# A change to a kernel

A Trainium2 kernel in raw Bass. Each change is traced through the code before it is run; then its result is given, and at the end why.

## The inputs

From the reference program:

~~~python
D_MODEL = 1024
BATCH = 1
SEQ = 512
DEPTH = 2
GRID_W = 64
CTX_LEN = 256
ROPE_BASE = 10000.0
Q_BLOCK = 128
EPS = 1e-6
MLA_HEADS = D_MODEL // 128
MLA_NOPE = 64
MLA_ROPE = 32
MLA_QK = MLA_NOPE + MLA_ROPE
MLA_V = 64
Q_LORA = 3 * D_MODEL // 8
KV_LORA = D_MODEL // 4
MLA_IN = Q_LORA + KV_LORA + MLA_ROPE
CONV_CH = D_MODEL // 2
CONV_K = 31
EVEN_IN = MLA_IN + 2 * CONV_CH
EVEN_OUT = MLA_HEADS * MLA_V + CONV_CH
RW_N = 64
RW_HEADS = D_MODEL // 128
RW_DIM = RW_HEADS * RW_N
DECAY_LORA = 64
ICLR_LORA = 64
GATE_LORA = 128
SHIFT_K = 3
RW_IN = 3 * RW_DIM + 2 * DECAY_LORA + 2 * ICLR_LORA + GATE_LORA
GN_EPS = 64e-5
NA_HEADS = D_MODEL // 128
NA_DIM = 64
WIN_H = 8
WIN_W = 16
NA_IN = 3 * NA_HEADS * NA_DIM
ODD_IN = RW_IN + NA_IN
ODD_OUT = RW_DIM + NA_HEADS * NA_DIM
N_EXPERTS = 16
D_EXPERT = D_MODEL
EC_FACTOR = 2
N_HEADS = 16
HEAD_DIM = D_MODEL // N_HEADS
HD = N_HEADS * HEAD_DIM
ROT_DIM = HEAD_DIM // 4
ROPE_THETA = 500000.0
N_KV_GROUPS = 2
CMP_LEN = 32
def setup_inputs(seed=0):
    out = dict(first_inputs(seed))
    for name, value in second_inputs(seed + 1).items():
        if name != "x":
            out[name + "_2"] = value
    return out
def setup_inputs(seed=0):
    import zlib
    import numpy as np
    out = dict(_drawn_inputs(seed))
    spreads = {}
    factors = {'norm1_g': 3.21,
     'mla_q_norm': 8.0,
     'mla_kv_norm': 7.194,
     'mla_q_g': 8.0,
     'mla_k_g': 8.0,
     'cv_dw_b': 5.405,
     'cv_ln_g': 4.174,
     'cv_ln_b': 8.0,
     'rw_w2': 4.635,
     'rw_k_k': 4.117,
     'rw_k_a': 3.308,
     'rw_r_k': 2.944,
     'rw_gn_g': 5.622,
     'rw_gn_b': 8.0,
     'na_q_g': 8.0,
     'na_k_g': 8.0,
     'na_rpb': 6.93,
     'a_norm_2': 4.938,
     'a_b_f_2': 2.942,
     'a_q_gain_2': 8.0,
     'a_k_gain_2': 7.623,
     'kv_norm_2': 8.0,
     'kc_pe_2': 8.0,
     'vc_pe_2': 63.198,
     'kc_gain_2': 8.0,
     'ks_gain_2': 8.0,
     'kw_gain_2': 8.0,
     'b_norm_2': 8.0,
     'b_b_gate_2': 49.39,
     'b_q_gain_2': 8.0,
     'f_norm_2': 2.744,
     'f_conv_b_2': 5.716}
    for name, (base, spread) in spreads.items():
        noise = np.random.default_rng([zlib.crc32(name.encode()), seed]).standard_normal(out[name].shape)
        drawn = base * np.exp(spread * noise) if base else spread * noise
        out[name] = __import__('jax').numpy.asarray(drawn.astype(out[name].dtype))
    for name, factor in factors.items():
        out[name] = (out[name] * factor).astype(out[name].dtype)
    return out
~~~

## The kernel

This version passes the check below. Parts that the changes do not touch are left out, as marked.

~~~python
from collections import namedtuple
from contextlib import ExitStack
import concourse.bass as bass
import numpy as np
from concourse import mybir
F32 = mybir.dt.float32
F32R = mybir.dt.float32r
I32 = mybir.dt.int32
ALU = mybir.AluOpType
ACT = mybir.ActivationFunctionType
AX_X = mybir.AxisListType.X
P = 128
D = 1024
KD = D // P
SEQ = 512
# ... lines 16 to 18 left out
NT = LT + CT
TOK = SEQ + CTX
# ... lines 21 to 41 left out
    def sem(self, name):
        s = self.nc.alloc_semaphore(f"{name}_{Stage.turn}", num=self.next)
        self.next += 1
        self.sems.append(s)
        return s
# ... lines 47 to 55 left out
        self.eng, self.sem, self.n = eng, sem, 0
# ... lines 57 to 63 left out
        block = st.block()
        @block.sync
        def _(sp):
            for dst, src in pairs:
                sp.dma_start(dst, src).then_inc(landed, 16)
            if mod is not None:
                mod.load_first(sp)
            sp.wait_ge(landed, 16 * len(pairs))
        @block.scalar
        def _(act):
            for dst, src in ahead:
                act.dma_start(dst, src).then_inc(ahead_landed, 16)
def modulation(nc, cT, padded, select4, ada_w, ada_b, modT, ident, first=(), rest=()):
    W, HK, NL, G = 512, 2, 8, 32
# ... lines 78 to 85 left out
        mod = st.sb("mod", [2, NCH * D])
# ... lines 87 to 102 left out
        block = st.block()
# ... lines 104 to 118 left out
        def _(act):
            act.wait_ge(zeroed, 1)
            act.wait_ge(first_landed, 16 * len(first))
            nc.scalar.activation(padded[:, :, 0:2], cT, ACT.Silu).then_inc(silu_ready, 1)
            for n in range(NCH):
                act.wait_ge(used, STEPS * (n + 1))
                if n >= 2:
                    act.wait_ge(summed, PER * (n - 1))
                nc.scalar.activation(sums[:, n % 2, :], ps[n % 2][:, :], ACT.Copy).then_inc(sums_kept, 1)
# ... lines 128 to 191 left out
    def __init__(self, nc, ctx, mods, groups, before, sums=None, per=4):
        self.nc, self.before, self.mods, self.per = nc, before, mods, per
# ... lines 194 to 307 left out
        block = st.block()
        @block.sync
        def _(sp):
            if first:
                mod.load_first(sp)
            if early is not None:
                early.load_first(sp)
            if mod is not None:
                mod.sync(sp, chunks)
                mod.store(sp, chunks)
# ... lines 318 to 386 left out
        def _(pool):
            for u, (first, count, gain, shift, k) in enumerate(units if shifted else ()):
                pool.wait_ge(kept, u + 1)
                nc.gpsimd.tensor_scalar(lowT[:, k, first * P:(first + count) * P], part[:, u % 4, 0:count * P],
                                        shift[:, k:k + 1], None, ALU.add).then_inc(low_ready, 1)
# ... lines 392 to 422 left out
    before = [sum(len(units(p)) for p in pieces[:c]) for c in range(len(pieces) + 1)]
# ... lines 424 to 437 left out
        block = st.block()
        @block.sync
        def _(sp):
            for c, (job, a, b) in enumerate(pieces):
                if early is not None and c < RING:
                    continue
                if c >= RING:
                    sp.wait_ge(split, c - RING + 1)
                sp.dma_start(land[:, c % RING, :, 0:b - a], wv[:, :, job[1] + a:job[1] + b]).then_inc(landed[c % RING], 16)
            if mod is not None:
                mod.load_first(sp)
        @block.gpsimd
        def _(pool):
            for k in range(len(low_landed)):
                pool.dma_start(hl[:, k, :], low_from[:, k, :]).then_inc(low_landed[k], 16)
            for dst, src in beside:
                pool.dma_start(dst, src).then_inc(beside_done, 16)
            if beside:
                pool.wait_ge(beside_done, 16 * len(beside))
# ... lines 457 to 539 left out
def normed_linear(nc, x, segments, h, w, jobs, ident, heads=(), RING=3, beside=(), early=None, arrived=None, guest=None,
                  conv=None):
    hh, hl = h
    PW, NB, HK, HD = 256, 4, KD // 2, 64
# ... lines 544 to 557 left out
    before = [sum(len(units(p)) for p in pieces[:c]) for c in range(len(pieces) + 1)]
    with Stage(nc) as st:
# ... lines 560 to 587 left out
        block = st.block()
        @block.sync
        def _(sp):
            for c, (job, a, b) in enumerate(pieces):
                if early is not None and c < RING:
                    continue
                if c >= RING:
                    sp.wait_ge(split, c - RING + 1)
                sp.dma_start(land[:, c % RING, :, 0:b - a], wv[:, :, job[1] + a:job[1] + b]).then_inc(landed[c % RING], 16)
                if guest is not None and c == RING - 1:
                    guest.load(sp)
        @block.gpsimd
        def _(pool):
            if conv is not None:
                conv.clear(pool)
# ... lines 603 to 620 left out
        def _(pe):
            def turn_tile(i):
                pe.wait_ge(normed, i + 1)
                for half in range(2):
                    if i >= 2:
                        pe.wait_ge(rows_split if not shifted else moved, 2 * (i - 2) + half + 1)
                    for k in range(HK):
                        kk = half * HK + k
                        mm = nc.tensor.transpose(tp[i % 2 * 2 + half][:, k, :], xn[:, i % 2, kk * P:(kk + 1) * P],
# ... lines 630 to 666 left out
        def _(act):
# ... lines 668 to 685 left out
            def rows_hi_part(i):
# ... lines 687 to 689 left out
                for half in range(2):
# ... lines 691 to 696 left out
                    for k in range(HK):
                        kk = half * HK + k
                        ins = nc.scalar.activation(hh[:, kk, cols], tp[i % 2 * 2 + half][:, k, :], ACT.Copy,
                                                   scale=gain[:, kk:kk + 1])
# ... lines 701 to 737 left out
        def _(dve):
# ... lines 739 to 757 left out
            def rows_lo_part(i):
# ... lines 759 to 761 left out
                for half in range(2):
                    ks = slice(half * HK, (half + 1) * HK)
                    src = tp[i % 2 * 2 + half]
                    if shift is not None:
# ... lines 766 to 768 left out
                        for k in range(HK):
                            kk = half * HK + k
                            ins = nc.vector.tensor_scalar(part[:, half, k, :], src[:, k, :], gain[:, kk:kk + 1],
                                                          shift[:, kk:kk + 1], ALU.mult, ALU.add)
# ... lines 773 to 777 left out
                    for k in range(HK):
                        kk = half * HK + k
                        ins = nc.vector.scalar_tensor_tensor(out=hl[:, kk, cols], in0=src[:, k, :],
                                                             scalar=gain[:, kk:kk + 1], in1=hh[:, kk, cols].bitcast(F32),
# ... lines 782 to 824 left out
            if guest is not None:
                guest.clear(chain)
# ... lines 827 to 872 left out
def product_norm(nc, parts, w, x, early, bufs, gain, nT, ffn, side):
    (oh, ol), (hh, hl) = parts, nT
    wh, wl, xn, row = bufs
    HK, NL, NC = KD // 2, 2, 4
# ... lines 877 to 891 left out
        block = st.block()
        @block.sync
        def _(sp):
            for c in range(NL, NC):
                c0, g = chunks[c]
                sp.wait_ge(split, HK + c - NL)
                sp.dma_start(land[:, c % NL, :, :], wv[g][:, :, c0:c0 + 512]).then_inc(landed[c % NL], 16)
            sp.dma_start(row, gain.partition_broadcast(P)).then_inc(row_landed, 16)
            ffn.early.load_first(sp)
            if side is not None:
                side.load_first(sp)
# ... lines 903 to 1055 left out
        block = st.block()
        @block.sync
        def _(sp):
            if mod is not None:
                mod.sync(sp, pieces)
                mod.store(sp, pieces)
        @block.tensor
        def _(pe):
            if mod is not None:
                mod.tensor(pe, pieces, mod_ps)
        @block.gpsimd
        def _(pool):
            for i, t in enumerate(tiles):
                pool.wait_ge(normed, i + 1)
                nc.gpsimd.tensor_tensor(z[:, t], z[:, t], gain.unsqueeze(1).broadcast_to([P, heads, dim]), ALU.mult) \
                    .then_inc(gained, 1)
            pool.wait_ge(gained, n)
        @block.scalar
        def _(act):
            if pre:
                act.wait_ge(assembled, 1)
            for i, t in enumerate(tiles):
                nc.scalar.activation(sq[:, i], z[:, t], ACT.Square).then_inc(squared, 1)
            act.wait_ge(mean_ready, 1)
            nc.scalar.activation(rt[:, :, :], ss[:, :, :], ACT.Sqrt).then_inc(root_ready, 1)
            if mod is not None:
                mod.scalar(act, pieces, mod_ps)
# ... lines 1083 to 1131 left out
        block = st.block()
        @block.sync
        def _(sp):
            if early is not None and rows is not None:
                early.load_first(sp)
            if rows is not None:
                sp.wait_ge(*rows)
            with nc.allow_non_contiguous_dma("rows to columns"):
                for dst, src in beside:
                    sp.dma_start(dst, src).then_inc(beside_landed, 16)
            if early is not None and rows is None:
                early.load_first(sp)
            if beside:
                sp.wait_ge(beside_landed, 16 * len(beside))
        @block.tensor
        def _(pe):
            for u, (srcs, dst, eng) in enumerate(jobs):
                if u >= 4:
                    pe.wait_ge(kept, u - 3)
                c = 0
                for s in srcs:
                    r, m = s.shape[0], s.shape[1]
                    mm = nc.tensor.transpose(ps[u % 4][0:m, c:c + r], s, ident[0:r, 0:r])
                    c += r
                mm.then_inc(turned, 1)
        @block.scalar
        def _(act):
            for u, (srcs, dst, _) in enumerate(jobs if split else ()):
                act.wait_ge(turned, u + 1)
                m, c = srcs[0].shape[1], sum(s.shape[0] for s in srcs)
                nc.scalar.activation(dst[0], ps[u % 4][0:m, 0:c], ACT.Copy).then_inc(hi_ready, 1)
        @block.vector
        def _(dve):
            for u, (srcs, dst, eng) in enumerate(jobs):
                dve.wait_ge(turned, u + 1)
                m, c = srcs[0].shape[1], sum(s.shape[0] for s in srcs)
                src = ps[u % 4][0:m, 0:c]
                if split:
                    dve.wait_ge(hi_ready, u + 1)
                    nc.vector.tensor_tensor(dst[1], src, dst[0].bitcast(F32), ALU.subtract).then_inc(kept, 1)
                elif eng is None:
                    nc.vector.tensor_copy(dst, src).then_inc(kept, 1)
                else:
                    eng(dst, src).then_inc(kept, 1)
# ... lines 1176 to 1183 left out
        block = st.block()
        @block.sync
        def _(sp):
            for dst, src in ahead:
                sp.dma_start(dst, src).then_inc(ahead_landed, 16)
        @block.gpsimd
        def _(pool):
            for u, (src, _, _) in enumerate(jobs):
                n = src.shape[1]
                if u >= 4:
                    pool.wait_ge(turned, u - 3)
                nc.gpsimd.tensor_copy(dup[u % 4][:, 0:n], src.unsqueeze(2).broadcast_to([P, n, 2, 64])) \
                    .then_inc(doubled, 1)
        @block.tensor
        def _(pe):
            for u, (src, _, _) in enumerate(jobs):
                pe.wait_ge(doubled, u + 1)
                if u >= 4:
                    pe.wait_ge(kept, u - 3)
                for i in range(src.shape[1]):
                    mm = nc.tensor.transpose(ps[u % 4][:, i * P:(i + 1) * P],
                                             dup[u % 4][:, i].rearrange("p y d -> p (y d)"), ident)
                mm.then_inc(turned, 1)
        @block.scalar
        def _(act):
            for u, (src, hi, _) in enumerate(jobs):
                act.wait_ge(turned, u + 1)
                nc.scalar.activation(hi, ps[u % 4][:, 0:src.shape[1] * P], ACT.Copy).then_inc(hi_ready, 1)
        @block.vector
        def _(dve):
            for u, (src, hi, lo) in enumerate(jobs):
                c = src.shape[1] * P
                dve.wait_ge(hi_ready, u + 1)
                if lo is None:
                    nc.vector.tensor_tensor(hi[64:P], ps[u % 4][64:P, 0:c], hi[64:P].bitcast(F32), ALU.subtract) \
                        .then_inc(kept, 1)
                else:
                    nc.vector.tensor_tensor(lo, ps[u % 4][:, 0:c], hi.bitcast(F32), ALU.subtract).then_inc(kept, 1)
# ... lines 1222 to 1266 left out
        block = st.block()
        @block.sync
        def _(sp):
            if early is not None:
                early.load_first(sp)
# ... lines 1272 to 1347 left out
        def _(pool):
            nc.gpsimd.memset(one[:, :], 1.0).then_inc(one_set, 1)
            pool.wait_ge(one_set, 1)
            for i, u in enumerate(units):
                p = pr[:, i % SB, 0:u[1]]
                pool.wait_ge(inv, i + 1)
                gate = one[:, :] if u[4] is None else u[4]
                nc.gpsimd.tensor_scalar(p, p, ri[:, i % SM:i % SM + 1], gate, ALU.mult, ALU.mult).then_inc(normed, 1)
# ... lines 1356 to 1402 left out
def vector_steps(nc, steps):
    with Stage(nc) as st:
        chained = st.sem("chained")
        block = st.block()
        @block.vector
        def _(dve):
            steps(Chain(dve, chained))
# ... lines 1410 to 1420 left out
        for _ in range(min(n, self.left())):
# ... lines 1422 to 1435 left out
class ConvBeside:
# ... lines 1437 to 1440 left out
    def enter(self, st):
        self.cleared, self.gated = st.sem("padding_cleared"), st.sem("gates_ready")
    def clear(self, pool):
        self.nc.gpsimd.memset(self.hp, 0.0).then_inc(self.cleared, 1)
# ... lines 1445 to 1450 left out
    def keep_gate(self, f0):
        def keep(ps, chain, f, r):
            if f0 + f == 0 and r[0] == 0:
                chain.eng.wait_ge(self.cleared, 1)
# ... lines 1455 to 1472 left out
def conv_norm(nc, acc, outT, gain, bias, ident, copy, early, loads):
    W = 4 * P
    with Stage(nc) as st:
# ... lines 1476 to 1490 left out
        block = st.block()
        @block.sync
        def _(sp):
            early.load_first(sp)
            sp.wait_ge(turned, NT)
            for dst, src in loads:
                sp.dma_start(dst, src).then_inc(gates_landed, 16)
            sp.wait_ge(gates_landed, 16 * len(loads))
        @block.gpsimd
        def _(pool):
            nc.gpsimd.tensor_copy(*copy).then_inc(moved, 1)
            pool.wait_ge(moved, 1)
        @block.tensor
        def _(pe):
            for t in range(NT):
                for c in range(4):
                    mm = nc.tensor.transpose(rows[t][:, c * P:(c + 1) * P], acc(c, t * P, (t + 1) * P), ident)
                mm.then_inc(turned, 1)
            for t in range(NT):
                pe.wait_ge(normed, t + 1)
                if t >= 2:
                    pe.wait_ge(kept, t - 1)
                for k in range(4):
                    mm = nc.tensor.transpose(cols[t % 2][:, k, :], xn[:, t % 3, k * P:(k + 1) * P], ident)
                mm.then_inc(back, 1)
        @block.scalar
        def _(act):
            act.wait_ge(var_ready, 1)
            nc.scalar.activation(rt[:, :], rt[:, :], ACT.Sqrt).then_inc(root_ready, 1)
            for t in range(NT):
                act.wait_ge(back, t + 1)
                for k in range(4):
                    ins = nc.scalar.activation(outT[:, k, t * P:(t + 1) * P], cols[t % 2][:, k, :], ACT.Silu,
                                               bias=bias[:, k:k + 1], scale=gain[:, k:k + 1])
                ins.then_inc(kept, 1)
# ... lines 1526 to 1550 left out
        block = st.block()
        @block.vector
        def _(dve):
            for row in range(2):
                nc.vector.scalar_tensor_tensor(out=gm[:, row, :], in0=modT[:, part, :, row], scalar=plus, in1=g,
                                               op0=ALU.add, op1=ALU.mult)
class RowGains:
    def __init__(self, nc, ctx, d, i, rows, mod_dram):
# ... lines 1559 to 1562 left out
        self.loads = [(self.hid[:, :], d["norm2_g"][i].partition_broadcast(P))]
        for r in range(rows):
            self.loads.append((self.gain[:, r, :], mod_dram[r, 4 * D:5 * D].partition_broadcast(P)))
            self.loads.append((self.shift[:, r, :], mod_dram[r, 3 * D:4 * D].partition_broadcast(P)))
# ... lines 1567 to 1570 left out
def mixture(nc, d, i, x, nt, mod_dram, cst, gains, arrived, landed, loaded):
    ident = cst["ident"]
    w1, w3, w2 = d["moe_w1"][i], d["moe_w3"][i], d["moe_w2"][i]
# ... lines 1574 to 1578 left out
    HK, QK = KD // 2, KD // 4
    LW, CW = D // 2, D // 4
    W = LW + (CW if CR else 0)
    order = [(w, 0, q) for w in (w1, w3) for q in range(4)]
    for e in range(1, E):
        order += [(w1, e, q) for q in range(4)] + [(w3, e, q) for q in range(4)] + [(w2, e - 1, q) for q in range(4)]
    order += [(w2, E - 1, q) for q in range(4)]
# ... lines 1586 to 1591 left out
    lat_rows = sum_dram.rearrange("t (n d) -> (t n) d", d=LW)
    ctx_rows = sum_dram.rearrange("t (n d) -> (t n) d", d=CW)
    with Stage(nc) as st:
# ... lines 1595 to 1624 left out
        py = st.ps("down_ps", [P, D])
# ... lines 1626 to 1650 left out
        block = st.block()
        before = list(loaded)
# ... lines 1653 to 1657 left out
        def _(sp):
# ... lines 1659 to 1671 left out
            for n in range(2):
                sp.dma_start(g2r[n * 64:(n + 1) * 64, 0:LW],
                             mod_dram[0, 5 * D + n * LW:5 * D + (n + 1) * LW].partition_broadcast(64)).then_inc(g2_landed, 16)
            for n in range(4 if CR else 0):
                sp.dma_start(g2r[n * 32:(n + 1) * 32, LW:W],
# ... lines 1677 to 1689 left out
        def _(pool):
# ... lines 1691 to 1704 left out
            for e in range(E):
# ... lines 1706 to 1711 left out
                scatter(e, 0, lat_rows, slice(0, LW))
                if CR:
                    scatter(e, 1, ctx_rows, slice(LW, W))
        @block.tensor
        def _(pe):
# ... lines 1717 to 1756 left out
            def turn_rows(e):
                pe.wait_ge(gathered[e % 2], 16 * (e // 2 + 1))
                for half in range(2):
                    for kk in range(HK):
                        k = half * HK + kk
                        c = k // QK * QK * P + k % QK
                        mm = nc.tensor.transpose(misc[half][:, kk * R:(kk + 1) * R], rows[e % 2][:, c:c + QK * P - 1:QK],
                                                 ident[0:R, 0:R])
                    mm.then_inc(rows_turned, 1)
            def latent_part(out, v, g):
# ... lines 1767 to 1769 left out
                for kk in range(QK):
                    k = q * QK + kk
                    for n in range(2):
                        mm = nc.tensor.matmul(out[n * 64:(n + 1) * 64, 0:LW], v[:, k, 0:LR],
                                              land[c][:, kk, n * LW:(n + 1) * LW], start=(k == 0), stop=(k == KD - 1),
# ... lines 1775 to 1777 left out
            def context_part(out, v, g):
                c = g % NL
                q = order[g][2]
                for kk in range(QK):
                    k = q * QK + kk
                    for n in range(4):
                        mm = nc.tensor.matmul(out[n * 32:(n + 1) * 32, LW:W], v[:, k, LR:R],
                                              land[c][:, kk, n * CW:(n + 1) * CW], start=(k == 0), stop=(k == KD - 1),
# ... lines 1786 to 1794 left out
            def turn_hidden(e):
                pe.wait_ge(hid_ready, e + 1)
                for part in range(NS):
                    for j in range(LW // P if part == 0 else CW // P):
                        c = part * LW + j // QK * QK * P + j % QK
# ... lines 1800 to 1870 left out
        def _(dve):
# ... lines 1872 to 1884 left out
            def rows_out(e, used_up):
# ... lines 1886 to 1888 left out
                for part, cols in ((0, slice(0, LW)), (1, slice(LW, W)))[0:NS]:
# ... lines 1890 to 1941 left out
QL, KVL, RD, DQ = 384, 256, 32, 96
CONV = 512
def even_layer(nc, d, x, modT, gates, cst, mod_dram, ahead, next_loads):
    ident = cst["ident"]
    seg = lambda g: [(0, LT, g, None), (LT, CT, g, None)]
    with ExitStack() as ctx:
# ... lines 1948 to 1951 left out
        with ExitStack() as c1:
            conv_rest = sb("conv_rest", [P, CTX + TOK], c1)
            gm = sb("gm1_0", [P, 2, KD], c1)
            U = sb("mla_in", [P, NT, QL + KVL + RD], c1)
# ... lines 1956 to 1969 left out
            with nc.sbuf_tensor("h1T_0", [P, KD, TOK], F32R) as hT, nc.sbuf_tensor("h1T_low_0", [P, KD, TOK], F32R) as hl:
                def keepU(c0):
                    return lambda ps, chain, t, a, b: nc.vector.tensor_copy(U[:, t, c0 + a:c0 + b], ps)
# ... lines 1973 to 1989 left out
            with ExitStack() as c2:
# ... lines 1991 to 1995 left out
                norm_turn(nc, U, QL, cq[0], seg(cst["q_norm"]), ident, lowT=cq[1], early=uq,
                          mod=mod, chunks=range(2), first=True, taps=taps)
                norm_turn(nc, U[:, :, QL:QL + KVL], KVL, ckv[0], seg(cst["kv_norm"]), ident, lowT=ckv[1], early=ukv,
# ... lines 1999 to 2011 left out
            def assemble(chain):
                last = nc.vector.tensor_copy(Z[:, :, :, 0:64].rearrange("p t h d -> p (t h) d"),
                                             V[:, :, :, 0:64].rearrange("p t h d -> p (t h) d"))
                for t in tiles:
                    last = nc.vector.tensor_copy(Z[:, t, :, 64:DQ], U[:, t, QL + KVL:].unsqueeze(1)
# ... lines 2017 to 2034 left out
        add_gated(nc, catT, KD, d["ev_w_out"], x, list(range(NT)), lambda t: gates[:, 0 if t < LT else 1, :], gains.loads,
# ... lines 2036 to 2067 left out
def wkv_direction(nc, back, LW, CC, AD, U, kk, V, YT, BS, S, em, etm, mid, spare, spare2, cst):
# ... lines 2069 to 2084 left out
    with Stage(nc) as st:
# ... lines 2086 to 2110 left out
        block = st.block()
# ... lines 2112 to 2122 left out
        def _(pool):
# ... lines 2124 to 2133 left out
            def key_rates(s):
# ... lines 2135 to 2139 left out
                chain(tt(Bt[:, :, :], sl(kk, order[s]), sl(AD, order[s]), ALU.mult))
            def scaled(s):
                r = U[:, 0:4, order[s]:order[s] + RC]
# ... lines 2143 to 2209 left out
        def _(dve):
# ... lines 2211 to 2213 left out
            def decay_sums(s):
# ... lines 2215 to 2217 left out
                tt(e1[:, :, :], sl(CC, c0), perk(mid[:, :, c0 // RC]), ALU.subtract).then_inc(sm["e1_ready"], 1)
                dve.wait_ge(sm["e1_ready"], s + 1)
                tt(At[s % 2][:, :, :], e1[:, :, :], sl(LW, c0), ALU.subtract).then_inc(sm["e2_ready"], 1)
            def effective_keys(s):
# ... lines 2222 to 2224 left out
                chain(stt(out=ke[:, :, :], in0=sl(AD, c0), scalar=1.0, in1=perk(cst["k_a"]), op0=ALU.subtract,
                          op1=ALU.mult))
                stt(out=ke[:, :, :], in0=ke[:, :, :], scalar=1.0, in1=U[:, 4:8, c0:c0 + RC], op0=ALU.add, op1=ALU.mult) \
                    .then_inc(sm["k_eff_ready"], 1)
            def scaled_queries(s):
                A = At[s % 2]
                dve.wait_ge(sm["exp2"], s + 1)
                stt(out=A[:, :, :], in0=sl(kk, order[s]), scalar=-1.0, in1=A[:, :, :], op0=ALU.mult, op1=ALU.mult) \
# ... lines 2233 to 2244 left out
            def scaled_state(s):
                c = order[s] // RC
                for p0 in (0, 64):
                    ins = tt(S0[s % 2][p0:p0 + 64, :, p0:p0 + 64], S[p0:p0 + 64, :, :],
                             em[p0:p0 + 64, :, c].unsqueeze(2).broadcast_to([64, 4, 64]), ALU.mult)
                ins.then_inc(sm["s0_ready"], 1)
            def new_state(s):
                c = order[s] // RC
                dve.wait_ge(sm["state_done"], s + 1)
                for p0 in (0, 64):
                    ins = tt(S[p0:p0 + 64, :, :], S0[s % 2][p0:p0 + 64, :, p0:p0 + 64],
# ... lines 2256 to 2258 left out
                chain(tt(S, S, etm[:, :, c].unsqueeze(2).broadcast_to([P, 4, 64]), ALU.mult))
            def output_rows(s):
                c0 = order[s]
                dve.wait_ge(sm["y_done"], lats[s] + 1)
                tt(sl(YT, c0), sl(YT, c0), yp, ALU.add).then_inc(sm["y_read"], 1)
# ... lines 2264 to 2320 left out
        def _(pe):
# ... lines 2322 to 2461 left out
                                if n < LC - 1 or hb == co:
                                    mm(bx[g][hb, cols], Pm[g][hb, q, :], X[g][hb, q, :], start=True, stop=True,
                                       skip_group_check=True)
                                ins = mm(bz[g][o, cols], X[g][hb, q, :], Pm[g][hb, q, :], start=True, stop=True,
                                         skip_group_check=True)
                        ins.then_inc(sm["xz_done"], 1)
                    side(s, n)
                side(s, LV - 1)
                for g in range(2):
                    pe.wait_ge(sm["z_kept"], 2 * LC * s + 2 * LC - 2 + g + 1)
                    for q in range(4):
                        ins = mm(bp[g][co, q * B:(q + 1) * B], Lb[g][ro, q, :], Z[s % 2][g][ro, q, ro], start=True,
                                 stop=True, skip_group_check=True)
                    ins.then_inc(sm["prod_done"], 1)
# ... lines 2476 to 2482 stand in the diff
        keepm = st.sb("keep", [P, TOK])
        LW2 = st.sb("difference", [P, TOK])
        tot = st.sb("total", [P, 4, NCHUNK])
        ps = [st.ps(f"lora_ps{i}", [P, 512]) for i in range(4)]
        summed = st.sem("summed")
        kept = st.sem("kept")
        sums = st.sem("sums_ready")
        chained = st.sem("chained")
        block = st.block()
        units = [(q, j, r) for q in range(2) for j in range(4) for r in ((0, SEQ), (SEQ, TOK))]
        chunks = range(2)
        mod_ps = [st.ps(f"ada_ps{i}", [P, 512]) for i in range(4)]
        @block.sync
        def _(sp):
            mod.load_first(sp)
# ... lines 2498 to 2503 stand in the diff
                if u >= 4:
                    pe.wait_ge(kept, u - 3)
                nc.tensor.matmul(ps[u % 4][:, 0:b - a], (w2, a2)[q][p0:p0 + 64, j * P:(j + 1) * P],
                                 T[p0:p0 + 64, q, a:b], start=True, stop=True).then_inc(summed, 1)
                if u == 7:
                    mod.partial(pe, 0, mod_ps)
            mod.total(pe, 0, mod_ps)
            mod.partial(pe, 1, mod_ps)
            mod.total(pe, 1, mod_ps)
        @block.scalar
        def _(act):
            for u, (q, j, (a, b)) in enumerate(units):
                act.wait_ge(summed, u + 1)
                nc.scalar.activation((LW, AD)[q][:, j, a:b], ps[u % 4][:, 0:b - a], ACT.Sigmoid,
                                     bias=cst[("w0", "a0")[q]][:, dr, j:j + 1]).then_inc(kept, 1)
# ... lines 2519 to 2521 left out
            nc.scalar.activation(em[:, :, :], mid[:, :, :], ACT.Exp)
            nc.scalar.activation(etm[:, :, :], tot[:, :, :], ACT.Exp)
# ... lines 2524 to 2527 left out
        def _(dve):
# ... lines 2529 to 2531 left out
            chain(nc.vector.memset(keepm[:, :], 1.0))
            chain(nc.vector.memset(km[:, :, 0:1], 0.0))
            for j in range(4):
                dve.wait_ge(kept, 2 * j + 2)
                chain(nc.vector.tensor_scalar(LW[:, j, :], LW[:, j, :], -DECAY, None, ALU.mult))
                chain(nc.vector.tensor_tensor_scan(CC[:, j, :], keepm[:, :], LW[:, j, :], 0.0, ALU.mult, ALU.add))
                if back:
                    nc.vector.tensor_copy(tot[:, j, :], by(CC)[:, j, :, RC - 1])
                    chain(nc.vector.tensor_tensor(LW2[:, :], LW[:, j, :], CC[:, j, :], ALU.subtract))
                    last = nc.vector.tensor_tensor(by(CC)[:, j], LW2[:, :].rearrange("p (c t) -> p c t", t=RC),
                                                   tot[:, j, :].unsqueeze(2).broadcast_to([P, NCHUNK, RC]), ALU.add)
                    chain(last)
            m, e = (RC // 2, 0) if back else (RC // 2 - 1, RC - 1)
# ... lines 2545 to 2551 stand in the diff
        eps = st.sb("eps", [P, 1])
        ps = [st.ps(f"norm_ps{i}", [P, 512]) for i in range(4)]
        eps_ready = st.sem("eps_ready")
        squared = st.sem("squared")
        summed = st.sem("summed")
        root = st.sem("root_ready")
        keyed = st.sem("keys_ready")
        chained = st.sem("chained")
        landed = st.sem("landed")
        chunks = range(4)
        mod_ps = [st.ps(f"ada_ps{i}", [P, 512]) for i in range(4)]
        block = st.block()
        units = [(j, r) for j in range(4) for r in ((0, SEQ), (SEQ, TOK))]
        @block.sync
        def _(sp):
            for dst, src in loads:
                sp.dma_start(dst, src).then_inc(landed, 16)
            mod.sync(sp, chunks)
# ... lines 2570 to 2575 stand in the diff
                nc.scalar.activation(kk[:, j, :], U[:, 4 + j, :], ACT.Copy, scale=cst["k_k"][:, j:j + 1]).then_inc(keyed, 1)
                act.wait_ge(keyed, j + 1)
                nc.scalar.activation(sq[:, j, :], kk[:, j, :], ACT.Square).then_inc(squared, 1)
                if j == 1:
                    mod.keep_partial(act, 0, mod_ps)
            act.wait_ge(eps_ready, 1)
            for u, (j, (a, b)) in enumerate(units):
                act.wait_ge(summed, u + 1)
                nc.scalar.activation(inv[:, j, a:b], ps[u % 4][:, 0:b - a], ACT.Sqrt, bias=eps[:, :]).then_inc(root, 1)
            mod.keep_total(act, 0, mod_ps)
            mod.keep_partial(act, 1, mod_ps)
            nc.scalar.activation(T[:, 0, :], T[:, 0, :], ACT.Tanh)
            nc.scalar.activation(T[:, 2, :], T[:, 2, :], ACT.Sigmoid)
            for c in chunks[2:]:
# ... lines 2590 to 2606 left out
        def _(dve):
            chain = Chain(dve, chained)
            nc.vector.memset(eps[:, :], 1e-12).then_inc(eps_ready, 1)
            for j in range(4):
                dve.wait_ge(root, 2 * j + 2)
                chain(nc.vector.reciprocal(inv[:, j, :], inv[:, j, :]))
                chain(nc.vector.tensor_tensor(kk[:, j, :], kk[:, j, :], inv[:, j, :], ALU.mult))
GN_EPS = 64e-5
def group_norm_gate(nc, YT, BS, VT, v_kept, T, g2, cst, catT, g2_dram, loads, landed, early):
    with Stage(nc) as st:
# ... lines 2617 to 2627 left out
        block = st.block()
        @block.sync
        def _(sp):
            sp.dma_start(VT, v_kept).then_inc(v_landed, 16)
            sp.dma_start(g2, g2_dram).then_inc(g2_landed, 16)
            for dst, src in loads:
                sp.dma_start(dst, src).then_inc(landed, 16)
            early.load_first(sp)
        @block.tensor
        def _(pe):
# ... lines 2638 to 2643 left out
            for j in range(4):
                pe.wait_ge(added, j + 1)
                spread(pm[j][:, :], YT[:, j, :], mean_summed)
# ... lines 2647 to 2650 left out
            for j in range(4):
                pe.wait_ge(centred, j + 1)
                nc.tensor.matmul(pm[j][:, :], g2[:, j * P:(j + 1) * P], T[:, 2, 0:SEQ], start=True, stop=True) \
                    .then_inc(gate_summed, 1)
        @block.gpsimd
        def _(pool):
            for j in range(4):
                pool.wait_ge(bonus_ready, j + 1)
                nc.gpsimd.tensor_tensor(YT[:, j, :], YT[:, j, :], sq[:, j, :], ALU.add).then_inc(added, 1)
            pool.wait_ge(added, 4)
        @block.scalar
        def _(act):
            for j in range(4):
                nc.scalar.activation(inv[:, j, :], BS[:, j, :], ACT.Copy, scale=cst["r_k"][:, j:j + 1]).then_inc(rated, 1)
            for j in range(4):
                act.wait_ge(centred, j + 1)
                nc.scalar.activation(sq[:, j, :], YT[:, j, :], ACT.Square).then_inc(squared, 1)
# ... lines 2668 to 2671 left out
            for j in range(4):
                act.wait_ge(scaled, j + 1)
                nc.scalar.activation(YT[:, j, :], YT[:, j, :], ACT.Identity, scale=cst["gn_g"][:, j:j + 1],
                                     bias=cst["gn_b"][:, j:j + 1]).then_inc(gained, 1)
        @block.vector
        def _(dve):
# ... lines 2678 to 2683 left out
            for j in range(4):
                dve.wait_ge(mean_summed, j + 1)
                nc.vector.scalar_tensor_tensor(out=YT[:, j, :], in0=pm[j][:, :], scalar=-1.0 / 64, in1=YT[:, j, :],
                                               op0=ALU.mult, op1=ALU.add).then_inc(centred, 1)
            for j in range(4):
# ... lines 2689 to 2691 left out
                tt(YT[:, j, :], YT[:, j, :], inv[:, j, :], ALU.mult).then_inc(scaled, 1)
            for j in range(4):
                dve.wait_ge(gained, j + 1)
                dve.wait_ge(gate_summed, j + 1)
                tt(catT[:, j, :], YT[:, j, :], pm[j][:, :], ALU.mult)
NDR = 14
def odd_layer(nc, d, x, modT, gates, cst, mod_dram, ahead, arrived):
# ... lines 2699 to 2701 left out
    with ExitStack() as outer, ExitStack() as ctx:
# ... lines 2703 to 2708 left out
        with nc.sbuf_tensor("h1T_1", [P, KD, TOK], F32) as hT:
# ... lines 2710 to 2749 left out
        U = sb("rk", [P, 8, TOK])
        T = sb("lora_in", [P, 3, TOK])
        V = sb("v_rows", [P, NT, RW])
        masks = {n: sb(n, list(d[n].shape)) for n in ("levels", "incl", "strict", "pair_ones")}
        S = sb("state", [P, 4, 64])
# ... lines 2755 to 2757 left out
        with nc.sbuf_tensor("h1T_low_1b", [P, KD, TOK], F32R) as hl:
# ... lines 2759 to 2770 left out
                return steps
            rg = [(0, SEQ), (SEQ, TOK)]
            linear(nc, (hh, hl), KD, d["od_w_in"],
                   [("feat", 0, 512, rg, shifted(U, 0, 0)), ("feat", 512, 512, rg, shifted(U, 4, 4)),
                    ("feat", 1024, 512, rg, shifted(VF, 0, 8)), ("feat", 1536, 384, rg, shifted(T, 0, 12))], RING=2,
                   low_from=low_dram, beside=odd_loads)
        kk, LW = hT[:, 0:4, :], hT[:, 4:8, :]
        BS = sb("bonus_rates", [P, 4, SEQ])
        with ExitStack() as c1:
            cst = cst | {n: b[...] for n, b in masks.items()}
            YT = x[:, LT:NT, :].rearrange("p t (u v) -> p (t u) v", v=SEQ)
            w2, a2 = (x[:, i // 2, i % 2 * 512:(i % 2 + 1) * 512] for i in (3, 4))
            with ExitStack() as c2:
# ... lines 2784 to 2801 stand in the diff
            group_norm_gate(nc, YT, BS, VT[:, :, :], v_kept, T, g2[:, :], cst, catT, d["rw_g2"],
                            [(x[:, 0:LT, :], x_kept), (gates[:, 0, :], mod_dram[0, 2 * D:3 * D].partition_broadcast(P))], x_landed, out_early)
        ctx.close()
        gains = RowGains(nc, outer, d, 1, 1, mod_dram)
        add_gated(nc, catT, KD, d["od_w_out"], x, tiles[:LT], lambda t: gates[:, 0, :], gains.loads, gains.combine, out_early,
                  (x_landed, 32))
        return gains
F_TILES = 2816 // P
NCMP = (SEQ - 32) // 16 + 1
def forget_sums(nc, F, b_f, negs):
    with Stage(nc) as st:
        fT = st.sb("fT", [H16, SEQ])
        ab = st.sb("abs", [H16, SEQ])
# ... lines 2815 to 2820 left out
        block = st.block()
        @block.scalar
        def _(act):
            act.wait_ge(absed, 1)
            nc.scalar.activation(ex[:, :], ab[:, :], ACT.Exp, scale=-1.0).then_inc(exped, 1)
            act.wait_ge(exped, 1)
            nc.scalar.activation(ex[:, :], ex[:, :], ACT.Ln, bias=1.0).then_inc(logged, 1)
# ... lines 2828 to 2848 left out
def forgetting(nc, d, x, cst, arrived):
    ident = cst["ident"]
    tiles = list(range(LT))
    with ExitStack() as ctx:
# ... lines 2853 to 2881 left out
        vector_steps(nc, constants)
# ... lines 2883 to 2902 left out
def conv_ffn(nc, d, layer, x, cst, product, side=None, out=None):
# ... lines 2904 to 2928 left out
        st = ctx.enter_context(Stage(nc))
# ... lines 2930 to 2943 left out
        block = st.block()
        rows = (2, 3, 0, 1)
        @block.sync
        def _(sp):
            for c in range(NL, CHUNKS):
                if c >= NL + AHEAD:
                    sp.wait_ge(split, c - NL + 1 - AHEAD)
                sp.dma_start(land[:, c % NL, :], source(c)).then_inc(landed[c % NL], 16)
            if out is not None:
                for i, t in enumerate(rows):
                    sp.wait_ge(row_added, i + 1)
                    sp.dma_start(out[0, t * P:(t + 1) * P, :], x[:, t, :]).then_inc(row_stored, 16)
                sp.wait_ge(row_stored, 16 * len(rows))
# ... lines 2957 to 3051 left out
class Positions:
    def __init__(self, nc, ctx, d):
# ... lines 3054 to 3071 left out
        vector_steps(nc, lambda chain: nc.vector.memset(pos[:, :], 0))
# ... lines 3073 to 3107 left out
class Compress:
    after = 1
    def __init__(self, nc, ident, w1, w2, loads, raw, pe_c, zc, vb, gain, cos, sin, stacks, compressed):
        self.nc, self.ident, self.w1, self.w2, self.loads = nc, ident, w1, w2, loads
# ... lines 3112 to 3130 left out
    def load(self, sp):
        for dst, src in self.loads:
            sp.dma_start(dst, src).then_inc(self.landed, 16)
    def clear(self, chain):
        chain(self.nc.vector.memset(self.blk[:, :, :, :, :], 0.0))
        self.nc.vector.memset(self.zc, 0.0)
        chain(self.nc.vector.memset(self.vb, 0.0))
# ... lines 3138 to 3164 left out
    def tensor(self, pe):
# ... lines 3166 to 3175 left out
        pe.wait_ge(self.landed, 16 * len(self.loads))
# ... lines 3177 to 3189 left out
        for g in range(2):
            for k in range(2):
                mm(self.out[0:32, g * 64:(g + 1) * 64], self.hid[:, k, 32 * g:32 * g + 32], self.w2[:, 0, k, :], start=(k == 0),
                   stop=(k == 1), skip_group_check=True)
        for g in range(2):
            for k in range(2):
                ins = mm(self.out[:, 128 + g * 64:192 + g * 64], self.rep[:, k, g].rearrange("p a b -> p (a b)"),
                         self.w2[:, 1, k, :], start=(k == 0), stop=(k == 1), skip_group_check=True)
# ... lines 3198 to 3250 left out
def compressed_attention(nc, qs, kch, kcl, ET, mask, gate, cst):
# ... lines 3252 to 3254 left out
    with Stage(nc) as st:
# ... lines 3256 to 3268 left out
        cleared = st.sem("cleared")
# ... lines 3270 to 3275 left out
        block = st.block()
# ... lines 3277 to 3316 left out
        def _(pool):
            for t in range(LT - 1):
                nc.gpsimd.memset(E[:, t, :, blocks[t]:], 0.0).then_inc(cleared, 1)
        @block.vector
        def _(dve):
# ... lines 3322 to 3331 left out
            def normalised(i):
# ... lines 3333 to 3342 left out
                if t < LT - 1:
                    dve.wait_ge(cleared, t + 1)
# ... lines 3345 to 3362 left out
        block = st.block()
        @block.tensor
        def _(pe):
            for t in range(LT):
                mm = nc.tensor.transpose(ps[:, t, :], gT[:, t * P:(t + 1) * P], ident[0:n, 0:n])
            mm.then_inc(turned, 1)
        @block.scalar
        def _(act):
            act.wait_ge(biased, 1)
            nc.scalar.activation(gt, gt, ACT.Sigmoid).then_inc(gated, 1)
            act.wait_ge(gated, 1)
        @block.vector
        def _(dve):
            for dst, src in copies:
                nc.vector.tensor_copy(dst, src)
            dve.wait_ge(turned, 1)
            nc.vector.tensor_tensor(gt, ps[:, :, :], bias.unsqueeze(1).broadcast_to(list(gt.shape)), ALU.add).then_inc(biased, 1)
def sparse_attention(nc, d, x, cst, side):
    ident = cst["ident"]
    tiles = list(range(LT))
    with ExitStack() as ctx:
# ... lines 3384 to 3396 left out
        with ExitStack() as c1:
# ... lines 3398 to 3401 left out
            w1, w2 = sb("cmp_w1", [P, 2, 16, 256], c1), sb("cmp_w2", [P, 2, 2, 64], c1)
            loads = [(w1[:, s], d[n + "_w1"].rearrange("(m p) h -> p m h", p=P)) for s, n in enumerate(("kc", "vc"))]
            loads += [(w2[:, s], d[n + "_w2"].rearrange("(k p) n -> p k n", p=P)) for s, n in enumerate(("kc", "vc"))]
# ... lines 3405 to 3421 left out
            guest = Compress(nc, ident, w1, w2, loads, raw, side.pe_c, zc[:, :, :, :], vb[:, :, :], cst["kc_gain"], C[:, LT], Sn[:, LT],
# ... lines 3423 to 3458 left out
def build(nc, d, out):
    with ExitStack() as ctx:
# ... lines 3461 to 3465 left out
        cst = {n: sb(n, list(d[n].shape)) for n in names}
# ... lines 3467 to 3469 left out
        loads = [(x[:, 0:LT, :], d["x"].rearrange("(t p) d -> p t d", p=P)),
                 (x[:, LT:NT, :], d["ctx"].rearrange("(t p) d -> p t d", p=P))]
        loads += [(cst[n][...], d[n]) for n in names if n not in ("conds", "ident")]
        loads += [(cst[n][...], d[n].partition_broadcast(P)) for n in wide]
        needed = [(cst[n][...], d[n]) for n in ("conds", "ident")]
        cst = {n: a[...] for n, a in cst.items()}
# ... lines 3476 to 3488 left out
        def ahead(c, groups, before, sums=None, per=4):
# ... lines 3490 to 3492 left out
        with nc.sbuf_tensor("gates0", [P, 2, D], F32) as gates:
            modulation(nc, cst["conds"], padded, select4[:, :], d["ada_w"][0], d["ada_b"][0], modT[0], cst["ident"],
                       needed, loads)
# ... lines 3496 to 3505 left out
        conv_ffn(nc, d, 1, x, cst, product, out=out)
def host_inputs(a):
    f = lambda v: np.ascontiguousarray(v)
    col = lambda v: f(np.asarray(v).reshape(-1, P).T)
# ... lines 3510 to 3518 left out
    o["cv_w"] = f(a["cv_dw_w"][0].T.reshape(4, P, -1).transpose(1, 0, 2))
# ... lines 3520 to 3532 left out
    o["shift_w"] = f(a["rw_shift_w"][0].T.reshape(15, P, 3).transpose(1, 0, 2))
# ... lines 3534 to 3537 left out
    for n in ("rw_w2", "rw_a2"):
# ... lines 3539 to 3541 left out
    before = (i[:, None] < i[None, :]).astype(np.float32)
    o["strict"] = np.stack([before, before.T], 1)
    o["incl"] = np.stack([before + o["ident"], before.T + o["ident"]], 1)
# ... lines 3545 to 3549 left out
    qc, kc, dr = i % 64, np.arange(64), np.arange(1, NDR + 1)
# ... lines 3551 to 3553 left out
    drow = dr[None, :] - (i // 64)[:, None]
# ... lines 3555 to 3573 left out
    n, q = np.arange(32), np.arange(SEQ).reshape(LT, P).T
# ... lines 3575 to 3588 left out
~~~

## The check

Each version is built for the chip and then run in the instruction-level simulator with its race detector on. The run must end, and the outputs must be finite and agree with the reference within bounds. A version can fail by a data race, a semaphore race, a deadlock, NaN or inf, wrong values, a read of memory that it has not written, or a refusal by the build. The simulator fills memory that was never written with NaN and refuses most reads of bytes that still belong to an earlier tile.

## Change 1, to the kernel above

~~~diff
--- before.py
+++ after.py
@@ -2476,7 +2476,7 @@
             between(NCHUNK - 1)
             solve(NCHUNK - 1)
             state(NCHUNK - 1)
-def decay_and_rate(nc, dr, T, LW, CC, AD, em, etm, mid, w2, a2, cst, mod):
+def decay_and_rate(nc, dr, T, LW, CC, AD, em, etm, mid, S, w2, a2, cst, mod):
     back = dr == 1
     p0 = 64 * dr
     with Stage(nc) as st:
@@ -2498,6 +2498,9 @@
             mod.sync(sp, chunks)
             mod.store(sp, chunks)
             sp.wait_ge(mod.stored, 16 * mod.mods["stores"])
+        @block.gpsimd
+        def _(pool):
+            nc.gpsimd.memset(S[:, :, :], 0.0)
         @block.tensor
         def _(pe):
             for u, (q, j, (a, b)) in enumerate(units):
@@ -2545,7 +2548,7 @@
             nc.vector.tensor_copy(mid[:, :, :], by(CC)[:, :, :, m])
             chain(nc.vector.tensor_tensor(tot[:, :, :], by(CC)[:, :, :, e], by(CC)[:, :, :, m], ALU.subtract))
             dve.sem_inc(sums, 1)
-def head_unit_keys(nc, U, kk, T, cst, mod, loads):
+def head_unit_keys(nc, U, kk, T, YT, cst, mod, loads):
     with Stage(nc) as st:
         sq = st.sb("squares", [P, 4, TOK])
         inv = st.sb("inverse_norm", [P, 4, TOK])
@@ -2570,6 +2573,9 @@
             mod.store(sp, chunks)
             sp.wait_ge(mod.stored, 80)
             sp.wait_ge(landed, 16 * len(loads))
+        @block.gpsimd
+        def _(pool):
+            nc.gpsimd.memset(YT[:, :, :], 0.0)
         @block.scalar
         def _(act):
             for j in range(4):
@@ -2784,18 +2790,14 @@
                 mod = ahead(c2, [(1, 2 * D)], 12)
                 turn(nc, [([VF[:, j, t * P:(t + 1) * P] for j in range(4)], V[:, t, :], None) for t in tiles], ident,
                      beside=[(v_kept, VF[:, :, 0:SEQ])], early=mod)
-                head_unit_keys(nc, U, kk, T, cst, mod, [(w2, d["rw_w2"]), (a2, d["rw_a2"])])
+                head_unit_keys(nc, U, kk, T, YT, cst, mod, [(w2, d["rw_w2"]), (a2, d["rw_a2"])])
             with ExitStack() as c2:
                 CC, AD = (sb(n, [P, 4, TOK], c2) for n in ("log_w_sum", "rate"))
                 em, etm, mid = (sb(n, [P, 4, NCHUNK], c2) for n in ("exp_mid", "exp_rest", "mid_sum"))
-                def clear(chain):
-                    nc.vector.memset(YT[:, :, :], 0.0)
-                vector_steps(nc, clear)
                 for dr in range(2):
-                    vector_steps(nc, lambda chain: nc.vector.memset(S[:, :, :], 0.0))
                     with ExitStack() as c3:
                         mod = ahead(c3, [(1, 4 * D + D * dr)], 16 + 2 * dr, per=2)
-                        decay_and_rate(nc, dr, T, LW, CC, AD, em, etm, mid, w2, a2, cst, mod)
+                        decay_and_rate(nc, dr, T, LW, CC, AD, em, etm, mid, S, w2, a2, cst, mod)
                     wkv_direction(nc, dr == 1, LW, CC, AD, U, kk, V, YT, BS, S[:, :, :], em, etm, mid,
                                   catT[:, 0:4, :], x[:, 0:LT, :], cst)
             VT, g2 = sb("v_turned", [P, 4, SEQ], c1), sb("g2", [P, RW], c1)
~~~

### Trace

1. The diff, hunk by hunk.
   - `decay_and_rate` gains a parameter `S`.
   - A Pool body is added there: `nc.gpsimd.memset(S[:, :, :], 0.0)`. It touches `state` [P, 4, 64] and no semaphore.
   - `head_unit_keys` gains a parameter `YT`.
   - A Pool body is added there: `nc.gpsimd.memset(YT[:, :, :], 0.0)`. It touches the view of `x[:, LT:NT, :]` and no semaphore.
   - The call of `head_unit_keys` passes `YT`. Two kinds of `vector_steps` stage are removed: the clear of YT, once, and the clear of S, once per direction. The call of `decay_and_rate` passes `S`.

2. Names and argument order. The definition `(nc, dr, T, LW, CC, AD, em, etm, mid, S, w2, a2, cst, mod)` and the call `decay_and_rate(nc, dr, T, LW, CC, AD, em, etm, mid, S, w2, a2, cst, mod)` agree at all fourteen places. `head_unit_keys(nc, U, kk, T, YT, cst, mod, [...])` matches its eight. `YT` is bound before the `with ExitStack() as c2` that holds the call, and `S = sb("state", [P, 4, 64])` earlier still. No name is used before it is bound.

3. Legality. Both targets are SBUF, and a Pool memset is a listed operation of that engine. YT is `x[:, 4:6, :]` seen as [128, 4, 512], 8 KiB per partition and contiguous. S is 1 KiB per partition. Neither is PSUM. No storage is added.

4. Does clearing YT one stage earlier destroy bytes still wanted? YT occupies x tiles 4 and 5. In `head_unit_keys` the DMAs write `w2` and `a2`: `i = 3` gives `x[:, 1, 512:1024]` and `i = 4` gives `x[:, 2, 0:512]`. Those are tiles 1 and 2. The printed ACT and DVE lines touch `kk`, `U`, `sq`, `inv`, `T` and `eps`, besides `cst`, PSUM and what `mod` uses; `kk` lives in `hT`, not in x. The bytes of tiles 4 and 5 have no printed reader in this stage, so the earlier time itself does no harm.

5. Is YT disturbed between its new clear and its first use? `decay_and_rate` for `dr = 0` reads w2 and a2 and writes LW, AD, CC, em, etm and mid. None of these is tile 4 or 5 of x. The first touch is in `wkv_direction`: `tt(sl(YT, c0), sl(YT, c0), yp, ALU.add)`, a read and write on DVE. One clear serves both directions, as before, since the second adds onto the first.

6. S over the two directions. For `dr = 0` the memset falls in `decay_and_rate`, then `wkv_direction` reads S through `scaled_state(0)`: `tt(S0[...], S[p0:p0 + 64, :, :], ...)`. For `dr = 1` S must be zeroed again, after `new_state` and `chain(tt(S, S, etm...))` of direction 0. The call is inside the `for dr` loop, so it runs twice. Inside `decay_and_rate` no other printed line touches S. Values would therefore be right if each memset is complete before the next stage.

7. What orders the memset completion? The removed code ran the same memset on DVE, without an increment, as the only work of a stage; within that stage, the stage's end alone carried it to later stages. Other DVE tails do likewise: the `gm` stage ends on a bare `scalar_tensor_tensor`, and `group_norm_gate` ends on a bare `tt(catT...)`. So the stage's end covers DVE. `Stage.block` itself is among the lines left out, so whether the same holds for Pool must be judged from what its users do.

8. The Pool tails that are printed. `conv_norm`: `nc.gpsimd.tensor_copy(*copy).then_inc(moved, 1)` then `pool.wait_ge(moved, 1)`, in a stage where no other printed line waits on `moved`. The head norm stage: the last line is `pool.wait_ge(gained, n)`. `group_norm_gate`: the last line is `pool.wait_ge(added, 4)`, even though PE already waits `added` up to 4. In `turn` for doubled rows, PE waits `doubled` up to the last unit. In `compressed_attention` DVE waits `cleared, t + 1`. Every printed Pool write whose tail can be seen is covered by a semaphore wait. The DVE tails are not treated so.

9. Does an ACT tail give the same signal? The gate stage has `.then_inc(gated, 1)` and `act.wait_ge(gated, 1)`, so the habit reaches ACT once. Yet `conv_norm` leaves the last `kept` increments of ACT without a printed waiter. Pool is the engine on which the practice has no printed exception.

10. Neighbours on Pool. The new memset has no companion in its body: no increment, no wait, nothing behind it. The Trainium skill's PSUM page says that the sequencer waits only for earlier instructions to be dispatched, not completed, and that a trailing sequencer instruction is not a completion signal; a drain is one. The GPSIMD page adds that completion gates only what waits on the instruction's semaphore. So unless the block's end drains Pool, a barrier passed by the Pool sequencer says nothing about the memset's writes.

11. Following YT. Pool writes [128, 4, 512] in `head_unit_keys`. No engine in that stage or in `decay_and_rate` waits on it. DVE in `wkv_direction` reads and writes YT after waits on `y_done`, a PE count. The elapsed time is long, but a race detector judges order, not time.

12. Following S. Pool writes it in `decay_and_rate`; DVE reads it in `scaled_state(0)` of the next stage. The waits printed in `decay_and_rate`, on `kept`, `summed` and `mod.stored`, count other engines' work. Direction 1 also has the reverse pair, DVE's last write of S against Pool's memset, which the drained DVE end covers.

13. The removed stages held no waits of their own, so only what their ends ordered goes with them.

14. Weighing. Indices, aliases, values and space all close. What stays open is one access pair of each kind: Pool memset of S (twice) and of YT (once) against DVE accesses in a later stage, with no semaphore on either memset. The block's end is not printed, and a full drain there would make the change safe. The self-waits at printed Pool tails, one of them redundant inside its stage, point to an end that does not drain Pool. The forecast is a data race on S or YT, with passing the near alternative.

Verdict before the run: it fails with a data race (chance of passing: 42 in 100).

### Result

The version failed with a data race.

~~~text
RaceCondition: Single-core race (core 0)
READ(state) without proper synchronization with prior op WRITE(state) which is Pool instruction #199, but this READ is only synchronized with Pool instructions through #198.
Prior Instruction I-14432 :  PL Memset out=[dt.float32@state_set:[[256, 128], [1, 256]]] mode=Const constant=0 
Current Instruction I-15040 : DVE TensorTensor out=[dt.float32@S_scaled0_24_set:[[512, 64], [128, 4], [1, 64]]] in=[dt.float32@state_set:[[256, 64], [1, 256]], dt.float32@exp_mid_set+4:[[24, 64], [6, 4], [0, 64]]] op=AluOpType.mult 
~~~

## Trying a fix

Step 12 found it: WRITE(state), Pool #199, I-14432, is the bare memset of `S`; READ(state), I-15040, is DVE's `tt` in `scaled_state` into `S_scaled0_24`, ordered only through Pool #198. The patch gives each memset an increment and a Pool wait; step 11's `YT` memset is just as bare.

~~~diff
--- before.py
+++ after.py
@@ -2488,4 +2488,5 @@
         kept = st.sem("kept")
         sums = st.sem("sums_ready")
+        cleared = st.sem("cleared")
         chained = st.sem("chained")
         block = st.block()
@@ -2501,5 +2502,6 @@
         @block.gpsimd
         def _(pool):
-            nc.gpsimd.memset(S[:, :, :], 0.0)
+            nc.gpsimd.memset(S[:, :, :], 0.0).then_inc(cleared, 1)
+            pool.wait_ge(cleared, 1)
         @block.tensor
         def _(pe):
@@ -2560,4 +2562,5 @@
         root = st.sem("root_ready")
         keyed = st.sem("keys_ready")
+        cleared = st.sem("cleared")
         chained = st.sem("chained")
         landed = st.sem("landed")
@@ -2576,5 +2579,6 @@
         @block.gpsimd
         def _(pool):
-            nc.gpsimd.memset(YT[:, :, :], 0.0)
+            nc.gpsimd.memset(YT[:, :, :], 0.0).then_inc(cleared, 1)
+            pool.wait_ge(cleared, 1)
         @block.scalar
         def _(act):
~~~

Each Pool body now reaches the stage's end only after its memset has completed, the form that `conv_norm` uses with `moved`, so the later DVE accesses are ordered. Each count is one increment against a wait for 1, so no deadlock follows. No storage is added. The remaining risks are one more semaphore number per stage and a left-out use of tiles 4 and 5 of `x`; both look small. Chance of passing: 92 in 100.

The patched version passed the check.

The run confirms that the four hunks together clear the race; the patched version was not run on a chip. The increment on the `S` memset and Pool's wait cure that fault, keep both clears on Pool and give up only Pool's freedom to reach the stage's end before its memset completes. The pair on `YT` was not tested alone: the message names only `state`, so the need for it is not proven.

## Why change 1 failed

The deciding rule comes from the failing run: in this kernel, reaching the stage's end does not order the last Pool instruction before an access in the next stage. The Trainium skill's GPSIMD page agrees that completion gates only what waits on the instruction's semaphore.

Before the change, the memset and the printed readers of `S` were all on DVE, which the stage's end covers.

On a chip the order is missing too, but a whole stage of other work separates the two accesses, so visible harm is unsettled.

The trace in hindsight. The decisive steps are 8, 10 and 12: the Pool tails that can be seen are covered by waits, the new memset has none, and `scaled_state` reads S on DVE.

Step 7's "the stage's end alone carried it" was said of DVE and of the removed stage itself: the old memsets, the printed readers of S and the first printed access to YT all ran on DVE (in the printed lines PE, Pool and ACT touch YT only later, in `group_norm_gate`). Step 12's "the drained DVE end" is shown by no printed line and no message; the last write of S there goes through `chain`.

Steps 7, 10, 13 and 14 rested on the left-out `Stage.block`; the failing run settles that its end does not order Pool's last instruction. Step 11's pair on YT stays open: only S is named. The memset of YT was issued before Pool #199, so it is among the Pool instructions through #198 that the reported read is ordered after; whether the first access to YT comes after that read rests on left-out lines. The patched version guards both. The counts in steps 2, 3 and 4 (14 and 8 arguments, 8 KiB, 1 KiB, tiles 1 and 2) recount correctly.

To carry over. When a clear moves from the engine that later uses the buffer to Pool, check that the first later access is ordered after the memset's completion, for example by a wait on the memset's semaphore in the engine that makes the access, or in Pool before the stage ends, since in this kernel the stage's end does not cover Pool's last instruction.
